# A change to a kernel

A Trainium2 kernel in Tile. Each change is traced through the code before it is run; then its result is given, and at the end why.

## The inputs

From the reference program:

~~~python
D_MODEL = 1024
BATCH = 1
SEQ = 1024
DEPTH = 1
D_HEAD = 64
A_WIDTH = D_MODEL // 4
B_HEADS = (D_MODEL // 2) // D_HEAD
B_WIDTH = B_HEADS * D_HEAD
C_WIDTH = D_MODEL // 4
D_MIX = A_WIDTH + B_WIDTH + C_WIDTH
SPLIT_SIZES = (A_WIDTH, A_WIDTH, A_WIDTH,
               B_WIDTH, B_WIDTH, B_WIDTH,
               C_WIDTH, C_WIDTH)
IN_COLS = sum(SPLIT_SIZES)
DILATED_BRANCHES = ((128, 1), (512, 4), (2048, 16))
BLK = 128
NUM_BUCKETS = 32
MAX_DISTANCE = 2048
SHORT_CONV = 3
CONFORMER_CONV = 31
FFN_CONV = 3
D_FF = ((8 * D_MODEL // 3 + 127) // 128) * 128
EPS = 1e-6
NEG = -1e30
kernel_name = 'hybrid_shortconv_dilatedattn_conformer_trunk'
_drawn_inputs = setup_inputs
def setup_inputs(seed: int = 0) -> dict:
    key = jax.random.key(seed)
    ks = jax.random.split(key, 20)
    f32 = jnp.float32
    def nrm(k, shape, scale):
        return jax.random.normal(k, shape, f32) * scale
    return {
        'x': nrm(ks[0], (BATCH, SEQ, D_MODEL), 1.0),
        'norm_mix_g': 1.0 + nrm(ks[1], (DEPTH, D_MODEL), 0.02),
        'w_in': nrm(ks[2], (DEPTH, D_MODEL, IN_COLS), D_MODEL ** -0.5),
        'conv_a_w': nrm(ks[3], (DEPTH, SHORT_CONV, A_WIDTH), SHORT_CONV ** -0.5),
        'conv_c_w': nrm(ks[4], (DEPTH, CONFORMER_CONV, C_WIDTH), CONFORMER_CONV ** -0.5),
        'conv_c_b': nrm(ks[5], (DEPTH, C_WIDTH), 0.02),
        'ln_c_g': 1.0 + nrm(ks[6], (DEPTH, C_WIDTH), 0.02),
        'ln_c_b': nrm(ks[7], (DEPTH, C_WIDTH), 0.02),
        'out_norm_g': 1.0 + nrm(ks[8], (DEPTH, D_MIX), 0.02),
        'w_out': nrm(ks[9], (DEPTH, D_MIX, D_MODEL), D_MIX ** -0.5),
        'norm_ffn_g': 1.0 + nrm(ks[10], (DEPTH, D_MODEL), 0.02),
        'w_up': nrm(ks[11], (DEPTH, D_MODEL, 2 * D_FF), D_MODEL ** -0.5),
        'conv_f_w': nrm(ks[12], (DEPTH, FFN_CONV, 2 * D_FF), FFN_CONV ** -0.5),
        'w_down': nrm(ks[13], (DEPTH, D_FF, D_MODEL), D_FF ** -0.5),
        'rel_bias': nrm(ks[14], (NUM_BUCKETS, B_HEADS), 0.5),
        'final_g': 1.0 + nrm(ks[15], (D_MODEL,), 0.02),
    }
def setup_inputs(seed=0):
    import zlib
    import numpy as np
    out = dict(_drawn_inputs(seed))
    spreads = {}
    factors = {'conv_c_b': 3.675,
     'ln_c_g': 5.919,
     'ln_c_b': 7.292,
     'out_norm_g': 3.947,
     'norm_ffn_g': 5.157,
     'final_g': 2.867}
    for name, (base, spread) in spreads.items():
        noise = np.random.default_rng([zlib.crc32(name.encode()), seed]).standard_normal(out[name].shape)
        drawn = base * np.exp(spread * noise) if base else spread * noise
        out[name] = __import__('jax').numpy.asarray(drawn.astype(out[name].dtype))
    for name, factor in factors.items():
        out[name] = (out[name] * factor).astype(out[name].dtype)
    return out
~~~

## The kernel

This version passes the check below.

~~~python
from contextlib import ExitStack
import math
import numpy as np
import concourse.bass as bass
import concourse.tile as tile
from concourse import mybir
F32 = mybir.dt.float32
F32R = mybir.dt.float32r
AF = mybir.ActivationFunctionType
ALU = mybir.AluOpType
P = 128
S = 1024
D = 1024
KT = D // P
TT = S // P
NH = 8
DFF = 2816
FT = DFF // P
EPS = 1e-6
NB = 32
MAXD = 2048
L = 1152
OFF = {}
_o = 0
for _n, _w in (("g1", 8), ("gout", 8), ("g2", 8), ("gf", 8), ("cwa", 6), ("cwc", 62),
               ("cbc", 2), ("lng", 2), ("lnb", 2), ("cwf", 3 * 44), ("eps", 1)):
    OFF[_n] = _o
    _o += _w
NPAR = _o
def body(tc, x_t, par, cst, rel, oneh, nlnc, wc, w_cols, wv, w_out, w_up, w_down, out):
    nc = tc.nc
    es = ExitStack()
    V, A, G, T = nc.vector, nc.scalar, nc.gpsimd, nc.tensor
    def pool(name, side=None, space=None, bufs=1):
        kw = dict(name=name, bufs=bufs)
        if space is not None:
            kw["space"] = space
        if side is not None:
            kw["side"] = side
        if space != bass.MemoryType.DRAM:
            kw["reuse_waits"] = "tile"
        cm = tc.tile_pool(**kw)
        return cm, cm.__enter__()
    def close(*cms):
        for cm in cms:
            cm.__exit__(None, None, None)
    PS = bass.MemoryType.PSUM
    ms = tc.manual_schedule(engines={mybir.EngineType.PE})
    ms.__enter__()
    c_dr, dr = pool("dr", space=bass.MemoryType.DRAM)
    c_const, const = pool("const", "left")
    c_w, wp = pool("w", "right")
    def f(ap):
        return ap.bitcast(F32)
    def split(src, hi, lo, lo_eng, g=None):
        if g is None:
            cp = A.copy(hi, src)
            lo_eng.tensor_tensor(out=lo, in0=src, in1=f(hi), op=ALU.subtract)
        else:
            cp = A.activation(out=hi, in_=src, func=AF.Copy, scale=g)
            V.scalar_tensor_tensor(out=lo, in0=src, scalar=g, in1=f(hi), op0=ALU.mult, op1=ALU.subtract)
        return cp
    def load_w(src, pl=None, lo_eng=None):
        pl = pl or wp
        raw = wp.tile([P, 1024], F32, name="w_raw", tag="w_raw", bufs=2)
        nc.sync.dma_start(out=raw, in_=src)
        nb = 2 if pl is wp else 3
        hi = pl.tile([P, 1024], F32R, name="w_hi", tag="w_hi", bufs=nb)
        lo = pl.tile([P, 1024], F32R, name="w_lo", tag="w_lo", bufs=nb)
        split(raw, hi, lo, lo_eng or G)
        return hi, lo
    def mm3(ps, whi, wlo, xhi, xlo, start, stop):
        T.matmul(ps, whi, xhi, start=start, stop=False)
        T.matmul(ps, whi, xlo, start=False, stop=False)
        T.matmul(ps, wlo, xhi, start=False, stop=stop)
    pr = const.tile([P, NPAR], F32, name="pr")
    nc.scalar.dma_start(out=pr, in_=par)
    ident = const.tile([P, P], F32, name="ident")
    ones = const.tile([P, 1], F32, name="ones")
    V.memset(ones, 1.0)
    def col(name, i):
        return pr[:, OFF[name] + i:OFF[name] + i + 1]
    def stat_mm(psum, sq, nt, tag="mm"):
        st = psum.tile([P, 8], F32, name="st_ps", tag=tag)
        for t in range(nt):
            T.matmul(st[:, t:t + 1], sq[:, t * P:(t + 1) * P], ones, start=True, stop=True)
        return st
    def stat_fin(st, scale, eps, nt):
        c = const.tile([P, 8], F32, name="st_c", tag="st_c", bufs=4)
        if eps is None:
            V.tensor_scalar(out=c[:, :nt], in0=st[:, :nt], scalar1=scale, scalar2=None, op0=ALU.mult)
        else:
            V.tensor_scalar(out=c[:, :nt], in0=st[:, :nt], scalar1=scale, scalar2=eps,
                            op0=ALU.mult, op1=ALU.add)
            A.activation(out=c[:, :nt], in_=c[:, :nt], func=AF.Sqrt)
            V.reciprocal(out=c[:, :nt], in_=c[:, :nt])
        return c
    n_scr = [0]
    def bcast_rows(psum, c, nrow, pl, tag="mm"):
        tp = psum.tile([P, P], F32, name="tr_ps", tag=tag)
        T.transpose(out=tp[:nrow, :], in_=c[:, :nrow], identity=ident)
        r = pl.tile([16, P], F32, name="tr_r", tag="tr_r", bufs=2)
        V.tensor_copy(r[:nrow], tp[:nrow, :])
        n_scr[0] += 1
        d = dr.tile([nrow, P], F32, name=f"scr{n_scr[0]}")
        nc.sync.dma_start(out=d, in_=r[:nrow])
        return d
    def row_to(d, dst):
        nc.sync.dma_start(out=dst, in_=d.rearrange("(o a) b -> o (a b)", o=1).broadcast_to([P, S]))
    def bcast(psum, c, dst, tag="mm"):
        row_to(bcast_rows(psum, c, 8, const, tag), dst)
    class Rows:
        def __init__(self, sq, scale):
            self.sq, self.scale = sq, scale
        def sums(self):
            self.ps = mmt("rows")
            for t in range(8):
                T.matmul(self.ps[:, t:t + 1], self.sq[:, t * P:(t + 1) * P], ones, start=True, stop=True)
            self.c = stat_fin(self.ps, self.scale, EPS, 8)
        def rows(self, dst):
            for t in range(8):
                T.matmul(self.ps[:, t * P:(t + 1) * P], self.c[:, t:t + 1].broadcast_to([P, P]), ident,
                         start=True, stop=True)
            A.copy(dst, self.ps)
    c_mm, mm = pool("mm", space=PS, bufs=4)
    def mmt(name):
        return mm.tile([P, 1024], F32, name=name, tag="mm")
    c_y, yp = pool("y", "right")
    yb = [yp.tile([P, S], F32, name=f"yb{i}") for i in range(4)]
    c_x, xp = pool("xg", "right")
    xh, xl = {}, {}
    for k in (4, 5, 6, 7, 0, 1, 2, 3):
        xh[k] = xp.tile([P, S], F32R, name=f"xh{k}")
        xl[k] = xp.tile([P, S], F32R, name=f"xl{k}")
    r1b = xp.tile([P, S], F32, name="r1b")
    c_a0, a0 = pool("a0", "left")
    c_ev, ev = pool("ev", "left")
    yc = [ev.tile([P, S], F32, name=f"yc{i}") for i in range(2)]
    def evt(name):
        return ev.tile([P, 1054], F32, name=name, tag="ev", bufs=6)
    acc = evt("acc")
    grp = [mmt(f"c{i}") for i in range(3)]
    grp_mm = []
    def group(k, hi, lo):
        for i in range(3):
            b = (k % 2) * 384 + i * P
            for h in range(2):
                hs = slice(h * 512, (h + 1) * 512)
                mm3(grp[i][:, hs], hi[:, b:b + P], lo[:, b:b + P], xh[k][:, hs], xl[k][:, hs],
                    k == 0, k == KT - 1)
    for k in range(KT):
        xr = yb[k] if k < 4 else (yc[k - 4] if k < 6 else a0.tile([P, S], F32, name="g", tag="g", bufs=2))
        xs = x_t[k * P:(k + 1) * P, :]
        cuts = [(0, 512), (512, 1024)] if k == 0 else [(0, 1024)]
        a, b = cuts[0]
        nc.sync.dma_start(out=xr[:, a:b], in_=xs[:, a:b])
        if k % 2 == 0:
            raw = wp.tile([P, 1024], F32, name="w_raw", tag="w_raw", bufs=2)
            hi = wp.tile([P, 1024], F32R, name="w_hi", tag="w_hi", bufs=2)
            lo = wp.tile([P, 1024], F32R, name="w_lo", tag="w_lo", bufs=2)
            for q in (k, k + 1):
                b = slice((q - k) * 384, (q - k) * 384 + 384)
                nc.sync.dma_start(out=raw[:, b], in_=wc[q])
                split(raw[:, b], hi[:, b], lo[:, b], G)
                if q == 0:
                    nc.sync.dma_start(out=xr[:, 512:], in_=xs[:, 512:])
        if k == 1:
            nc.scalar.dma_start(out=ident, in_=cst)
        for a, b in cuts:
            split(xr[:, a:b], xh[k][:, a:b], xl[k][:, a:b], V, col("g1", k))
        sq = acc if k == 0 else evt("sq")
        A.activation(out=sq[:, :S], in_=xr, func=AF.Square)
        if k:
            V.tensor_tensor(out=acc[:, :S], in0=acc[:, :S], in1=sq[:, :S], op=ALU.add)
        grp_mm.append((k, hi, lo))
        if k == 5:
            for q in grp_mm:
                group(*q)
            grp_mm = []
        if k == 7:
            r1c = stat_fin(stat_mm(mm, acc, 8), 1.0 / D, EPS, 8)
            r1col = const.tile([P, 8], F32, name="r1col")
            V.tensor_copy(r1col, r1c)
            group(*grp_mm[0])
            bcast(mm, r1col, r1b)
            group(*grp_mm[1])
    hooks = {}
    def proj(i, name):
        hi, lo = load_w(w_cols[i])
        ps = mmt(name)
        for k in range(KT):
            for h in range(2):
                hs = slice(h * 512, (h + 1) * 512)
                ks = slice(k * P, (k + 1) * P)
                mm3(ps[:, hs], hi[:, ks], lo[:, ks], xh[k][:, hs], xl[k][:, hs], k == 0, k == KT - 1)
            for fn in hooks.pop(k, ()):
                fn()
        return ps
    def hook(k, fn):
        hooks.setdefault(k, []).append(fn)
    def stat_hook(sq, scale, eps, k0, k1, then):
        box = {}
        def first():
            box["c"] = stat_fin(stat_mm(mm, sq, 8), scale, eps, 8)
        hook(k0, first)
        hook(k1, lambda: then(bcast_rows(mm, box["c"], 8, const)))
    u = [evt("u0"), None]
    PADC = 30
    def c_val(i, ps):
        G.memset(u[i][:, :PADC], 0.0)
        V.tensor_tensor(out=u[i][:, PADC:PADC + S], in0=ps, in1=r1b, op=ALU.mult)
    def c_gate(i, ps):
        t = evt("gt")
        V.tensor_tensor(out=t[:, :S], in0=ps, in1=r1b, op=ALU.mult)
        A.activation(out=t[:, :S], in_=t[:, :S], func=AF.Sigmoid)
        V.tensor_tensor(out=u[i][:, PADC:PADC + S], in0=u[i][:, PADC:PADC + S], in1=t[:, :S], op=ALU.mult)
    def c_conv(i, taps):
        for j in taps:
            if j == 30:
                A.activation(out=yc[i], in_=u[i][:, PADC:PADC + S], func=AF.Identity,
                             scale=col("cwc", 30 * 2 + i), bias=col("cbc", i))
            else:
                V.scalar_tensor_tensor(out=yc[i], in0=u[i][:, j:j + S], scalar=col("cwc", j * 2 + i), in1=yc[i],
                                       op0=ALU.mult, op1=ALU.add)
    ps_g1 = proj(0, "cg1")
    c_val(0, grp[0])
    c_gate(0, grp[1])
    u[1] = evt("u1")
    c_val(1, grp[2])
    c_gate(1, ps_g1)
    vd = dr.tile([TT, P, NH * P], F32, name="vd")
    vps = [mmt(f"v{i}") for i in range(4)]
    for k in range(KT):
        if k % 2 == 0:
            raw = wp.tile([P, 1024], F32, name="w_raw", tag="w_raw", bufs=2)
            nc.sync.dma_start(out=raw.rearrange("p (b c) -> p b c", b=2),
                              in_=wv[k:k + 2].rearrange("b p c -> p b c"))
            hi = wp.tile([P, 1024], F32R, name="w_hi", tag="w_hi", bufs=2)
            lo = wp.tile([P, 1024], F32R, name="w_lo", tag="w_lo", bufs=2)
            split(raw, hi, lo, G)
        b = slice((k % 2) * 512, (k % 2) * 512 + 512)
        for t in range(TT):
            ts = slice(t * P, (t + 1) * P)
            mm3(vps[t // 2][:, (t % 2) * 512:(t % 2) * 512 + 512],
                xh[k][:, ts], xl[k][:, ts], hi[:, b], lo[:, b], k == 0, k == KT - 1)
    conv = [(i, j) for j in range(30, -1, -1) for i in (0, 1)]
    NFREE = 30
    for i, j in conv[:NFREE]:
        c_conv(i, (j,))
    for t0 in range(0, TT, 2):
        vts = []
        for t in (t0, t0 + 1):
            pv = vps[t0 // 2][:, (t % 2) * 512:(t % 2) * 512 + 512].rearrange("p (h c) -> p h c", c=64)
            vt = ev.tile([P, 8, 2, 64], F32R, name="vt", tag="fr", bufs=6)
            A.activation(out=vt[:, :, 0, :], in_=pv, func=AF.Copy, scale=r1col[:, t:t + 1])
            vts.append((t, pv, vt))
        for t, pv, vt in vts:
            vlast = V.scalar_tensor_tensor(out=vt[:, :, 1, :], in0=pv, scalar=r1col[:, t:t + 1],
                                           in1=f(vt[:, :, 0, :]), op0=ALU.mult, op1=ALU.subtract)
            nc.sync.dma_start(out=vd[t], in_=f(vt.rearrange("p h e c -> p (h e c)")))
    def conv_rest(n):
        with tc.issue_after(vlast.ins):
            for i, j in conv[cpos[0]:cpos[0] + n]:
                c_conv(i, (j,))
        cpos[0] += n
    cpos = [NFREE]
    fs = dr.tile([NH, P, L], F32, name="fs")
    rel_t = evt("rel_t")[:, :P]
    V.memset(rel_t, 0.0)
    nc.scalar.dma_start(out=rel_t[:NB, :NH], in_=rel)
    def strip_load(oq, lo_, w):
        nc.scalar.dma_start(out=oq[:, :w], in_=oneh[:, lo_:lo_ + w])
        nc.scalar.dma_start(out=oq[:NH, 512:512 + w], in_=nlnc[:, lo_:lo_ + w])
    def bias_strip(oq, lo_, w):
        fps = mmt("fps")
        if w < 512:
            strip_load(oq, lo_, w)
        T.matmul(fps[:, :w], rel_t, oq[:, :w], start=True, stop=True)
        V.scalar_tensor_tensor(out=oq[:NH, 512:512 + w], in0=fps[:NH, :w], scalar=-1.0,
                               in1=oq[:NH, 512:512 + w], op0=ALU.mult, op1=ALU.add)
        nc.scalar.dma_start(out=fs[:, :, lo_:lo_ + w],
                            in_=oq[:NH, 512:512 + w].rearrange("h (o l) -> h o l", o=1).broadcast_to([NH, P, w]))
    strip_load(yb[2], 0, 512)
    strip_load(yb[3], 512, 512)
    def sumsq(tiles, pl_tile):
        a = pl_tile("ss_a")
        for i, t in enumerate(tiles):
            if i == 0:
                A.activation(out=a[:, :S], in_=t, func=AF.Square)
            else:
                s = pl_tile("ss_s")
                A.activation(out=s[:, :S], in_=t, func=AF.Square)
                V.tensor_tensor(out=a[:, :S], in0=a[:, :S], in1=s[:, :S], op=ALU.add)
        return a
    qk = [dr.tile([2, P, S], F32, name=f"qk{i}") for i in range(8)]
    def proj_qk(i, pos, tmp=None):
        ps = proj(pos, "qk")
        t = tmp[0] if tmp else evt("qt")
        if i < 4:
            V.scalar_tensor_tensor(out=t[:, :S], in0=ps, scalar=-0.125, in1=r1b, op0=ALU.mult, op1=ALU.mult)
        else:
            V.tensor_tensor(out=t[:, :S], in0=ps, in1=r1b, op=ALU.mult)
        if tmp:
            hi, lo = tmp[1:]
        else:
            hi = ev.tile([P, S], F32R, name="q_hi", tag="fr", bufs=6)
            lo = ev.tile([P, S], F32R, name="q_lo", tag="fr", bufs=6)
        split(t[:, :S], hi, lo, V)
        nc.sync.dma_start(out=qk[i][0], in_=f(hi))
        nc.sync.dma_start(out=qk[i][1], in_=f(lo))
    yd = [dr.tile([2, P, S], F32, name=f"yd{i}") for i in range(4)]
    def a_gate(i):
        t = evt("ah")
        V.tensor_tensor(out=t[:, :S], in0=proj(1 + 3 * i, "ah"), in1=r1b, op=ALU.mult)
        G.tensor_tensor(out=t[:, :S], in0=t[:, :S], in1=r1b, op=ALU.mult)
        return t
    def a_conv(i, t):
        pd = evt("pd")
        G.memset(pd[:, :2], 0.0)
        V.tensor_tensor(out=pd[:, 2:2 + S], in0=proj(2 + 3 * i, "ac"), in1=t[:, :S], op=ALU.mult)
        A.activation(out=t[:, :S], in_=pd[:, 2:2 + S], func=AF.Copy, scale=col("cwa", 2 * 2 + i))
        for j in (1, 0):
            V.scalar_tensor_tensor(out=t[:, :S], in0=pd[:, j:j + S], scalar=col("cwa", j * 2 + i),
                                   in1=t[:, :S], op0=ALU.mult, op1=ALU.add)
        G.tensor_tensor(out=t[:, :S], in0=t[:, :S], in1=r1b, op=ALU.mult)
    def a_out(i, t):
        V.tensor_tensor(out=yb[i], in0=proj(3 + 3 * i, "ab"), in1=t[:, :S], op=ALU.mult)
    conv_rest(7)
    t0 = a_gate(0)
    conv_rest(6)
    hook(3, lambda: bias_strip(yb[2], 0, 512))
    hook(5, lambda: bias_strip(yb[3], 512, 512))
    a_conv(0, t0)
    hook(5, lambda: bias_strip(yb[2], 1024, 128))
    conv_rest(6)
    a_out(0, t0)
    conv_rest(100)
    lna = evt("ln_a")
    V.tensor_tensor(out=lna[:, :S], in0=yc[0], in1=yc[1], op=ALU.add)
    t1 = a_gate(1)
    lnm = evt("ln_m")
    stat_hook(lna, 1.0 / 256, None, 4, 6, lambda d: row_to(d, lnm[:, :S]))
    a_conv(1, t1)
    for i in (0, 1):
        V.tensor_tensor(out=yc[i], in0=yc[i], in1=lnm[:, :S], op=ALU.subtract)
    a = sumsq(yc, evt)
    lnr = evt("ln_r")
    stat_hook(a, 1.0 / 256, EPS, 5, 7, lambda d: row_to(d, lnr[:, :S]))
    a_out(1, t1)
    aa = sumsq(yb[:2], evt)
    def norm(tiles, o, rb):
        for i, t in enumerate(tiles):
            V.scalar_tensor_tensor(out=t, in0=t, scalar=col("gout", o + i), in1=rb[:, :S],
                                   op0=ALU.mult, op1=ALU.mult)
            hi = ev.tile([P, S], F32R, name="q_hi", tag="fr", bufs=6)
            lo = ev.tile([P, S], F32R, name="q_lo", tag="fr", bufs=6)
            split(t, hi, lo, V)
            nc.sync.dma_start(out=yd[o % 4 + i][0], in_=f(hi))
            nc.sync.dma_start(out=yd[o % 4 + i][1], in_=f(lo))
    rba = evt("gn_r")
    stat_hook(aa, 1.0 / 256, EPS, 4, 6, lambda d: row_to(d, rba[:, :S]))
    proj_qk(0, 7)
    for i in (0, 1):
        V.scalar_tensor_tensor(out=yc[i], in0=yc[i], scalar=col("lng", i), in1=lnr[:, :S],
                               op0=ALU.mult, op1=ALU.mult)
        A.activation(out=yc[i], in_=yc[i], func=AF.Silu, bias=col("lnb", i))
    ac = sumsq(yc, evt)
    norm(yb[:2], 0, rba)
    rbc = evt("gn_r")
    stat_hook(ac, 1.0 / 256, EPS, 3, 5, lambda d: row_to(d, rbc[:, :S]))
    proj_qk(4, 8)
    norm(yc, 6, rbc)
    proj_qk(1, 9)
    proj_qk(5, 10, (yb[2], yb[3].bitcast(F32R), yb[2].bitcast(F32R)))
    close(c_ev, c_mm)
    c_a1, a1 = pool("a1", "left")
    pss = {}
    for n, bufs in (("S", 1), ("L", 1), ("T", 2), ("V", 2), ("F", 1)):
        pss[n] = pool("ps" + n, space=PS, bufs=bufs)
    psS, psL, psT, psV, psF = (pss[n][1] for n in "SLTVF")
    def load_head(h):
        j, s = h // 2, (h % 2) * 64
        sa = a0.tile([P, S], F32R, name="sa", tag="sa", bufs=2)
        sb = a0.tile([P, S], F32R, name="sb", tag="sb", bufs=2)
        sm = a0.tile([P, S], F32R, name="sm", tag="sm", bufs=2)
        g = a0.tile([P, S], F32, name="g", tag="g", bufs=2)
        vv = a0.tile([P, TT, P], F32R, name="vv", tag="vv", bufs=2)
        for dst, src in ((sa, qk[j][0:1]), (sb, qk[j][1:2])):
            G.dma_start(out=dst, in_=src[:, s:s + 64, :].broadcast_to([2, 64, S]))
        G.dma_start(out=sm, in_=qk[4 + j][:, s:s + 64, :])
        fv = fs[h].rearrange("p l -> (p l)")[127:127 + P * (L - 1)].rearrange("(p l) -> p l", p=P)
        nc.sync.dma_start(out=g, in_=fv[:, :S])
        G.dma_start(out=vv, in_=vd[:, :, h * P:(h + 1) * P].rearrange("t p c -> p t c"))
        return sa, sb, sm, g, vv
    NPT = 3
    pth = [a1.tile([P, 4 * P], F32R, name=f"pth{i}") for i in range(NPT)]
    ptl = [a1.tile([P, 4 * P], F32R, name=f"ptl{i}") for i in range(NPT)]
    NPZ = 2
    pzh = [a1.tile([P, 4 * P], F32R, name=f"pzh{i}") for i in range(NPZ)]
    pzl = [a1.tile([P, 4 * P], F32R, name=f"pzl{i}") for i in range(NPZ)]
    for t in pzh + pzl:
        V.memset(f(t[:, :P]), 0.0)
    cnt = {"pt": 0, "pz": 0}
    den = [a1.tile([P, 16], F32, name=f"den{j}") for j in range(4)]
    mn = a1.tile([P, 64], F32, name="mn")
    SEG = {0: [256], 1: [256], 2: [384], 3: [512], 4: [512, 256], 5: [512, 256], 6: [512, 384], 7: [512, 512]}
    heads = {0: load_head(0), 1: load_head(1)}
    mark = {}
    def score(h, qi):
        sa, sb, sm, g, _ = heads[h]
        n = (qi + 1) * P
        if qi < 4:
            ps = psS.tile([P, 512], F32, name="s_ps", tag="s_ps")
        else:
            ps = psL.tile([P, 1024], F32, name="l_ps", tag="l_ps")
        o = 0
        for w in SEG[qi]:
            T.matmul(ps[:, o:o + w], sa[:, qi * P:(qi + 1) * P], sm[:, o:o + w], start=True, stop=False)
            T.matmul(ps[:, o:o + w], sb[:, qi * P:(qi + 1) * P], sm[:, o:o + w], start=False, stop=True)
            o += w
        p = a1.tile([P, (qi // 2 + 1) * 256], F32, name=f"p{qi // 2}", tag=f"p{qi // 2}", bufs=2)
        ix = h * 8 + qi
        m0 = 896 - P * qi
        V.tensor_tensor_reduce(out=p[:, :n], in0=ps[:, :n], in1=g[:, m0:m0 + n], op0=ALU.add, op1=ALU.min,
                               scale=1.0, scalar=3e38, accum_out=mn[:, ix:ix + 1])
        dc = (h % 2) * 8 + qi
        mark["exp"] = A.activation(out=p[:, :n], in_=p[:, :n], func=AF.Exp, scale=-1.0, bias=mn[:, ix:ix + 1],
                     accum_out=den[h // 2][:, dc:dc + 1])
        return p
    pvt = {}
    def t_chunk(h, pi, k0):
        p0, p1 = prob.get((h, 2 * pi)), prob.get((h, 2 * pi + 1))
        last = k0 == 2 * pi
        bl = [(p0, k0), (p1, k0)] + ([] if last else [(p0, k0 + 1)]) + [(p1, k0 + 1)]
        tp = psT.tile([P, 512], F32, name="t_ps", tag="t_ps")
        for i, (p, kj) in enumerate(bl):
            T.transpose(out=tp[:, i * P:(i + 1) * P], in_=p[:, kj * P:(kj + 1) * P], identity=ident)
        n = len(bl) * P
        if last:
            i = cnt["pz"] % NPZ
            cnt["pz"] += 1
            th, tl, o = pzh[i], pzl[i], P
        else:
            i = cnt["pt"] % NPT
            cnt["pt"] += 1
            th, tl, o = pth[i], ptl[i], 0
        mark[pi, k0] = A.copy(th[:, o:o + n], tp[:, :n])
        mark["v", pi, k0] = V.tensor_tensor(out=tl[:, o:o + n], in0=tp[:, :n], in1=f(th[:, o:o + n]), op=ALU.subtract)
        return h, pi, k0, th, tl
    def pv_chunk(h, pi, k0, th, tl):
        nk = 2 * pi + 2
        last = k0 == 2 * pi
        if pi % 2 == 0 and k0 == 0:
            pvt[h] = psV.tile([P, 512], F32, name="pv_ps", tag="pv_ps")
        ov = pvt[h][:, (pi % 2) * 256:(pi % 2) * 256 + 256]
        vv = heads[h][4]
        for kj in (k0, k0 + 1):
            w = vv[:, kj, :]
            for ii, t in enumerate((th, tl)):
                if not last:
                    r = t[:, (kj - k0) * 256:(kj - k0) * 256 + 256]
                elif kj == k0:
                    r = t[:, P:3 * P]
                else:
                    z = t[:, :P]
                    r = bass.AP(tensor=z.tensor, offset=z.offset, ap=[z.ap[0], [3 * P, 2], [1, P]])
                T.matmul(ov, w, r, start=(kj == 0 and ii == 0), stop=(kj == nk - 1 and ii == 1))
        if pi % 2 == 1 and last:
            pv = pvt[h]
            s, o = (0, 64) if h % 2 == 0 else (64, 0)
            tmp = a1.tile([P, 512], F32, name="pv_t", tag="pv_t", bufs=2)
            A.copy(tmp[s:s + 64, :], pv[o:o + 64, :])
            hs = slice((pi // 2) * 512, (pi // 2) * 512 + 512)
            V.tensor_tensor(out=yb[h // 2][s:s + 64, hs], in0=pv[s:s + 64, :], in1=tmp[s:s + 64, :], op=ALU.add)
            if pi == 3 and h % 2 == 1:
                finish_pair(h // 2)
    def pair_den(j):
        V.reciprocal(out=den[j], in_=den[j])
        d = bcast_rows(psS, den[j], 16, const, tag="s_ps")
        rb = a1.tile([P, S], F32, name="rden", tag="rden", bufs=1)
        for z in range(2):
            nc.sync.dma_start(out=rb[z * 64:(z + 1) * 64, :],
                              in_=d[z * 8:(z + 1) * 8].rearrange("(o a) b -> o (a b)", o=1).broadcast_to([64, S]))
        return rb
    def finish_pair(j):
        V.tensor_tensor(out=yb[j], in0=yb[j], in1=rden.pop(j), op=ALU.mult)
    rden = {}
    def more_qk():
        for i, pos in ((2, 11), (6, 12), (3, 13), (7, 14)):
            whi, wlo = load_w(w_cols[pos])
            for h in range(2):
                hs = slice(h * 512, (h + 1) * 512)
                ps = psF.tile([P, 512], F32, name="f_ps", tag="f_ps")
                for k in range(KT):
                    ks = slice(k * P, (k + 1) * P)
                    mm3(ps, whi[:, ks], wlo[:, ks], xh[k][:, hs], xl[k][:, hs], k == 0, k == KT - 1)
                    if k < KT - 1:
                        yield 1
                t = a1.tile([P, 512], F32, name="f_t", tag="f_t", bufs=1)
                if i < 4:
                    V.scalar_tensor_tensor(out=t, in0=ps, scalar=-0.125, in1=r1b[:, hs], op0=ALU.mult, op1=ALU.mult)
                else:
                    V.tensor_tensor(out=t, in0=ps, in1=r1b[:, hs], op=ALU.mult)
                hi = a1.tile([P, 512], F32R, name="f_hi", tag="f_hi", bufs=1)
                lo = a1.tile([P, 512], F32R, name="f_lo", tag="f_lo", bufs=1)
                split(t, hi, lo, G)
                nc.sync.dma_start(out=qk[i][0][:, hs], in_=f(hi))
                nc.sync.dma_start(out=qk[i][1][:, hs], in_=f(lo))
                yield 2
    yh, yl = [None] * 8, [None] * 8
    xp2 = []
    later = {}
    AC, BB = (0, 1, 6, 7), (2, 3, 4, 5)
    def load_half(i, pl=None):
        raw = wp.tile([P, 1024], F32, name="w_raw", tag="w_raw", bufs=2)
        nc.sync.dma_start(out=raw[:, :512], in_=w_out[i])
        if pl is not None:
            whi, wlo = pl.tile([P, 512], F32R, name="w3_hi"), pl.tile([P, 512], F32R, name="w3_lo")
        else:
            whi = wp.tile([P, 1024], F32R, name="w_hi", tag="w_hi", bufs=2)
            wlo = wp.tile([P, 1024], F32R, name="w_lo", tag="w_lo", bufs=2)
        mark["w"] = split(raw[:, :512], whi[:, :512], wlo[:, :512], G)
        return whi, wlo
    def out_ac():
        close(c_x)
        later["xp"], px = pool("xp", "right")
        later["yac"], pa = pool("yac", "right")
        for i in AC:
            yh[i] = pa.tile([P, S], F32R, name=f"yh{i}")
            yl[i] = pa.tile([P, S], F32R, name=f"yl{i}")
        for d in range(8):
            xp2.append(px.tile([P, S], F32, name=f"xp{d}"))
        for i in AC:
            for e, t in enumerate((yh[i], yl[i])):
                G.dma_start(out=t, in_=yd[i % 4][e])
            yield 0
        nxt = load_half(0)
        for d in range(8):
            whi, wlo = nxt
            if d < 7:
                nxt = load_half(2 * d + 2)
            with tc.issue_after(mark["w"].ins):
                for q in ((0, 1) if d == 0 else (d + 1,) if d < 7 else ()):
                    nc.scalar.dma_start(out=xp2[q], in_=x_t[q * P:(q + 1) * P, :])
            for h in range(2):
                hs = slice(h * 512, (h + 1) * 512)
                ps = psF.tile([P, 512], F32, name="f_ps", tag="f_ps")
                for n, k in enumerate(AC):
                    ks = slice(n * P, (n + 1) * P)
                    mm3(ps, whi[:, ks], wlo[:, ks], yh[k][:, hs], yl[k][:, hs], n == 0, n == 3)
                    if n < 3:
                        yield 1
                V.tensor_tensor(out=xp2[d][:, hs], in0=ps, in1=xp2[d][:, hs], op=ALU.add)
                yield 2
    def both():
        yield from more_qk()
        yield from out_ac()
    fill = both()
    state = {"credit": 0.0, "cool": 0}
    def slot(rate, cap=2):
        state["credit"] += rate
        if state["cool"]:
            state["cool"] -= 1
            return
        for _ in range(cap):
            if state["credit"] < 1:
                return
            state["credit"] -= 1
            if next(fill, 0) != 1:
                state["cool"] = COOL
                return
    prob = {}
    chunks = [(h, pi, k0) for h in range(NH) for pi in range(4) for k0 in range(0, 2 * pi + 2, 2)]
    LAG, RATE, COOL = 2, 0.82, 1
    due = {}
    for i, (h, pi, k0) in enumerate(chunks):
        if k0 == 0:
            a = 4 if pi == 0 else 3
            due.setdefault(max(i - a, -1), []).append((h, 2 * pi))
            due.setdefault(max(i - a + 1, -1), []).append((h, 2 * pi + 1))
    def emit_scores(i):
        for h, qi in due.get(i, ()):
            prob[h, qi] = score(h, qi)
            if i < 0:
                slot(1)
    emit_scores(-1)
    pend = []
    for i, ch in enumerate(chunks):
        emit_scores(i)
        slot(RATE)
        pend.append(t_chunk(*ch))
        if ch[1:] == (3, 2) and ch[0] % 2 == 1:
            rden[ch[0] // 2] = pair_den(ch[0] // 2)
        slot(RATE)
        if len(pend) > LAG:
            pv_chunk(*pend.pop(0))
        if i % 10 == 3 and 10 < i < 70:
            heads[i // 10 + 1] = load_head(i // 10 + 1)
    for q in pend:
        pv_chunk(*q)
    for _ in fill:
        pass
    close(*(cm for cm, _ in reversed(list(pss.values()))))
    c_mm, mm = pool("mm3", space=PS, bufs=4)
    close(c_a1, c_a0)
    c_h, hp = pool("h2", "left")
    hh_ = [hp.tile([P, S], F32R, name=f"hh{k}") for k in range(KT)]
    hl_ = [hp.tile([P, S], F32R, name=f"hl{k}") for k in range(KT)]
    r2b = hp.tile([P, S], F32, name="r2b")
    c_e3, e3 = pool("e3", "left")
    close(later["yac"])
    c_yb, ybp = pool("ybl", "right")
    rbb = e3.tile([P, S], F32, name="rbb")
    acc2 = e3.tile([P, S], F32, name="acc2")
    for j in range(4):
        yh[2 + j] = ybp.tile([P, S], F32R, name=f"yh{2 + j}")
        yl[2 + j] = ybp.tile([P, S], F32R, name=f"yl{2 + j}")
        g = 3, (2, 6, 6, 6)[j]
        with tc.issue_after(mark[g].ins), tc.issue_after(mark["v", *g].ins):
            split(yb[j], yh[2 + j], yl[2 + j], V, col("gout", 2 + j))
    ssb = None
    for j in range(4):
        s_ = e3.tile([P, S], F32, name="sq2", tag="sq2", bufs=2)
        A.activation(out=s_, in_=yb[j], func=AF.Square)
        if ssb is None:
            ssb = s_
        else:
            V.tensor_tensor(out=ssb, in0=ssb, in1=s_, op=ALU.add)
    x2d = [dr.tile([P, S], F32, name=f"x2d{d}") for d in range(8)]
    def ob_post(d, ps):
        xb = e3.tile([P, S], F32, name="xb2", tag="xb2", bufs=2)
        V.tensor_tensor(out=xb, in0=ps, in1=rbb, op=ALU.mult)
        G.tensor_tensor(out=xb, in0=xb, in1=xp2[d], op=ALU.add)
        nc.sync.dma_start(out=x2d[d], in_=xb)
        split(xb, hh_[d], hl_[d], V, col("g2", d))
        if d == 0:
            A.activation(out=acc2, in_=xb, func=AF.Square)
        else:
            sq = e3.tile([P, S], F32, name="sq2", tag="sq2", bufs=2)
            A.activation(out=sq, in_=xb, func=AF.Square)
            V.tensor_tensor(out=acc2, in0=acc2, in1=sq, op=ALU.add)
    wt, obp = {}, {}
    def ob(d, ns):
        if d not in wt:
            wt[d] = load_half(2 * d + 1, e3 if d == 2 else None)
            obp[d] = mmt("ob")
        for n in ns:
            k = BB[n]
            ks = slice(n * P, (n + 1) * P)
            for h in range(2):
                hs = slice(h * 512, (h + 1) * 512)
                mm3(obp[d][:, hs], wt[d][0][:, ks], wt[d][1][:, ks], yh[k][:, hs], yl[k][:, hs], n == 0, n == 3)
    rb = Rows(ssb, 1.0 / 512)
    ob(0, (0, 1, 2))
    ob(1, (0, 1, 2))
    ob(0, (3,))
    ob(1, (3,))
    ob(2, (0, 1))
    rb.sums()
    ob(2, (2,))
    rb.rows(rbb)
    ob_post(0, obp[0])
    ob_post(1, obp[1])
    ob(2, (3,))
    ob_post(2, obp[2])
    for d in range(3, 8):
        ob(d, (0, 1, 2, 3))
        ob_post(d, obp[d])
    close(c_e3, c_yb, later["xp"], c_y)
    c_act, ap_ = pool("act", "right")
    act = [ap_.tile([P, S], F32, name=f"act{j}") for j in range(FT)]
    c_ea, eap = pool("ea", "right")
    c_u, up = pool("u", "left")
    NU = 2
    ut = [up.tile([P, S + 2], F32, name=f"ut{i}") for i in range(NU)]
    for t in ut:
        G.memset(t[:, :2], 0.0)
    iu = [0]
    def up_mm(ps, w, k):
        for h in range(2):
            hs = slice(h * 512, (h + 1) * 512)
            kk = slice(k * P, (k + 1) * P)
            mm3(ps[:, hs], w[0][:, kk], w[1][:, kk], hh_[k][:, hs], hl_[k][:, hs], k == 0, k == KT - 1)
    def up_post(ps, m):
        t = ut[iu[0] % NU]
        iu[0] += 1
        V.tensor_tensor(out=t[:, 2:], in0=ps, in1=r2b, op=ALU.mult)
        c = up.tile([P, S], F32, name="cv", tag="cv", bufs=2)
        A.activation(out=c, in_=t[:, 2:], func=AF.Copy, scale=col("cwf", 2 * 44 + m))
        for j in (1, 0):
            V.scalar_tensor_tensor(out=c, in0=t[:, j:j + S], scalar=col("cwf", j * 44 + m), in1=c,
                                   op0=ALU.mult, op1=ALU.add)
        return c
    def up_tail(j, pg, pl_):
        cg = up_post(pg, j)
        A.activation(out=cg, in_=cg, func=AF.Silu)
        cv = up_post(pl_, FT + j)
        V.tensor_tensor(out=act[j], in0=cg, in1=cv, op=ALU.mult)
    r2 = Rows(acc2, 1.0 / D)
    for j in range(FT):
        wg, wl_ = load_w(w_up[2 * j]), load_w(w_up[2 * j + 1])
        pg, pl_ = mmt("pg"), mmt("pl")
        if j == 0:
            for ks in (range(4), range(4, 8)):
                for ps, w in ((pg, wg), (pl_, wl_)):
                    for k in ks:
                        up_mm(ps, w, k)
                        if ps is pl_ and k == 4:
                            r2.sums()
                        if ps is pl_ and k == 5:
                            r2.rows(r2b)
        else:
            for k in range(KT):
                up_mm(pg, wg, k)
            if j == 1:
                up_tail(0, *hold)
            for k in range(KT):
                up_mm(pl_, wl_, k)
        if j == 0:
            hold = pg, pl_
        else:
            up_tail(j, pg, pl_)
    close(c_u, c_h, c_mm)
    c_dn, dn = pool("dn", "left")
    c_dp, dps = pool("dps", space=PS)
    LAG = 3
    NBUF = LAG + 1
    def wd_tiles(kt, h):
        hs = slice(h * 512, (h + 1) * 512)
        raw = wp.tile([P, D], F32, name="w_raw", tag="w_raw", bufs=2)
        nc.sync.dma_start(out=raw, in_=w_down[kt * P:(kt + 1) * P, :])
        early = h == 0 and kt < 2
        pl, tg, nb = (wp, "w", 2) if early else (dn, "wd", NBUF)
        wh = pl.tile([P, D], F32R, name=f"{tg}_hi", tag=f"{tg}_hi", bufs=nb)
        wl = pl.tile([P, D], F32R, name=f"{tg}_lo", tag=f"{tg}_lo", bufs=nb)
        split(raw, wh, wl, V if kt % 4 == 3 or early else G)
        pl, nb = (eap, 1) if h == 0 and kt == 0 else (dn, NBUF)
        ah = pl.tile([P, 512], F32R, name="a_hi", tag="a_hi", bufs=nb)
        al = pl.tile([P, 512], F32R, name="a_lo", tag="a_lo", bufs=nb)
        split(act[kt][:, hs], ah, al, G if h == 0 and kt == 1 else V)
        return wh, wl, ah, al
    class Final:
        def __init__(self, h, o, n, pool):
            self.h, self.o, self.n, self.pool = h, o, n, pool
            self.x, self.sq = [], None
            self.acc = dn.tile([P, 512], F32, name="acc3", tag="acc3", bufs=2)
        def post(self, d, ps):
            o, n = self.o, self.n
            t = x3[d][:, o:o + n]
            V.tensor_tensor(out=t, in0=ps[:, o:o + n], in1=t, op=ALU.add)
            if d == 0:
                A.activation(out=self.acc[:, :n], in_=t, func=AF.Square)
            else:
                sq = dn.tile([P, 512], F32, name="sq3", tag="sq3", bufs=2)
                A.activation(out=sq[:, :n], in_=t, func=AF.Square)
                if d < 7:
                    V.tensor_tensor(out=self.acc[:, :n], in0=self.acc[:, :n], in1=sq[:, :n], op=ALU.add)
                self.sq = sq
            if d in self.pool:
                A.activation(out=t, in_=t, func=AF.Copy, scale=col("gf", d))
            self.x.append(t)
        def sums(self, st):
            nt = self.n // P
            for t in range(nt):
                for i, q in enumerate((self.acc, self.sq)):
                    T.matmul(st[:, t:t + 1], q[:, t * P:(t + 1) * P], ones, start=i == 0, stop=i == 1)
            self.c = stat_fin(st, 1.0 / D, EPS, nt)
        def rows(self, rp):
            n = self.n
            for t in range(n // P):
                T.matmul(rp[:, t * P:(t + 1) * P], self.c[:, t:t + 1].broadcast_to([P, P]), ident,
                         start=True, stop=True)
            self.r3 = dn.tile([P, 512], F32, name="r3", tag="r3", bufs=2)
            A.copy(self.r3[:, :n], rp[:, :n])
        def store(self):
            o, n = self.o + self.h * 512, self.n
            for d in range(8):
                t, r = self.x[d], self.r3[:, :n]
                if d in self.pool:
                    G.tensor_tensor(out=t, in0=t, in1=r, op=ALU.mult)
                else:
                    V.scalar_tensor_tensor(out=t, in0=t, scalar=col("gf", d), in1=r, op0=ALU.mult, op1=ALU.mult)
                nc.sync.dma_start(out=out[d * P:(d + 1) * P, o:o + n], in_=t)
    fin = None
    for h in range(2):
        parts = ((0, 512),) if h == 0 else ((0, 256), (256, 256))
        first, last_ = ((0,), (FT - 1,)) if h == 0 else ((0, FT - LAG), (FT - LAG - 1, FT - 1))
        hs = slice(h * 512, (h + 1) * 512)
        ps = {}
        tiles = {}
        def dmm(d, kt, o=0, n=512):
            if d not in ps:
                ps[d] = dps.tile([P, 512], F32, name=f"d_ps{d}", tag=f"d_ps{d}")
            wh, wl, ah, al = tiles[kt]
            ds = slice(d * P, (d + 1) * P)
            mm3(ps[d][:, o:o + n], wh[:, ds], wl[:, ds], ah[:, o:o + n], al[:, o:o + n], kt in first, kt in last_)
        for kt in range(FT - LAG):
            tiles[kt] = wd_tiles(kt, h)
            for d in range(7):
                dmm(d, kt)
            if kt == 0 and fin is not None:
                p7 = dps.tile([P, 512], F32, name="st3", tag="d_ps7")
                fin.sums(p7)
            if kt == 1 and fin is not None:
                fin.rows(p7)
                fin.store()
            if kt == LAG - 1:
                for q in range(kt + 1):
                    dmm(7, q)
            elif kt >= LAG:
                dmm(7, kt)
        for kt in range(FT - LAG, FT):
            tiles[kt] = wd_tiles(kt, h)
        x3 = [dn.tile([P, 512], F32, name=f"x3_{d}", tag=f"x3_{d}") for d in range(8)]
        for d in range(8):
            nc.sync.dma_start(out=x3[d], in_=x2d[d][:, hs])
        if h:
            for d in range(8):
                V.tensor_tensor(out=x3[d], in0=ps[d], in1=x3[d], op=ALU.add)
        for pt, (o, n) in enumerate(parts):
            cur = Final(h, o, n, range(8) if h and not pt else (2, 5))
            for d in range(8):
                for kt in range(FT - LAG, FT):
                    dmm(d, kt, o, n)
                cur.post(d, ps[d])
                if pt and d == 2:
                    fin.sums(ps[0])
                if pt and d == 4:
                    fin.rows(ps[1])
                    fin.store()
            if pt:
                cur.sums(ps[0])
            fin = cur
    fin.rows(ps[1])
    fin.store()
    close(c_dp, c_dn, c_ea, c_act, c_w, c_const, c_dr)
    ms.__exit__(None, None, None)
def _consts():
    d = 1023 - np.arange(L)
    dd = np.maximum(d, 0)
    me = NB // 2
    big = me + (np.log(np.maximum(dd, 1) / me) / math.log(MAXD / me) * (NB - me)).astype(np.int64)
    bucket = np.where(dd < me, dd, np.minimum(big, NB - 1))
    oneh = np.zeros((P, L), np.float32)
    oneh[bucket, np.arange(L)] = 1.0
    c = ((d <= 128).astype(int) + ((d % 4 == 0) & (d <= 512)) + (d % 16 == 0)) * (d >= 0)
    nl = np.where(c > 0, -np.log(np.maximum(c, 1)), 1e30).astype(np.float32)
    return oneh, np.ascontiguousarray(np.broadcast_to(nl, (NH, L)))
def _layout(x, norm_mix_g, w_in, conv_a_w, conv_c_w, conv_c_b, ln_c_g, ln_c_b, out_norm_g, w_out,
            norm_ffn_g, w_up, conv_f_w, w_down, rel_bias, final_g):
    asc = np.ascontiguousarray
    def cols(v):
        v = np.asarray(v)
        n = v.shape[-1] // P
        return v.reshape(-1, n, P).transpose(2, 0, 1).reshape(P, -1)
    par = np.concatenate([cols(a) for a in (norm_mix_g[0], out_norm_g[0], norm_ffn_g[0], final_g, conv_a_w[0],
                                            conv_c_w[0], conv_c_b[0], ln_c_g[0], ln_c_b[0], conv_f_w[0])] + [np.full((P, 1), EPS, np.float32)], axis=1)
    def tiles(w):
        n = w.shape[1] // P
        return w.reshape(KT, P, n, P).transpose(2, 1, 0, 3).reshape(n, P, KT * P)
    wi = np.asarray(w_in[0])
    t = tiles(wi)
    first = np.concatenate([wi[:, 2304:2432], wi[:, 2560:2688], wi[:, 2432:2560]], axis=1).reshape(KT, P, 384)
    order = [21] + [0, 4, 2, 1, 5, 3] + [6, 10, 7, 11, 8, 12, 9, 13]
    wu = tiles(np.asarray(w_up[0]))
    wu = wu.reshape(2, FT, P, 1024).transpose(1, 0, 2, 3).reshape(2 * FT, P, 1024)
    oneh, nlnc = _consts()
    wo = tiles(np.asarray(w_out[0])).reshape(KT, P, KT, P)[:, :, [0, 1, 6, 7, 2, 3, 4, 5], :]
    wo = wo.reshape(KT, P, 2, 512).transpose(0, 2, 1, 3).reshape(2 * KT, P, 512)
    return [asc(np.asarray(x)[0].T), asc(par), np.eye(P, dtype=np.float32), asc(rel_bias), oneh, nlnc,
            asc(first), asc(t[order]), asc(wi[:, 1792:2304].reshape(KT, P, 512)),
            asc(wo), asc(wu), asc(w_down[0])]
def kernel(**inputs):
    import concourse.bacc as bacc
    from concourse.bass_utils import run_bass_kernel_spmd
    arrs = _layout(**{k: np.asarray(v) for k, v in inputs.items()})
    nc = bacc.Bacc("TRN2", target_bir_lowering=False, num_devices=1)
    arrays, aps = {}, []
    for i, a in enumerate(arrs):
        arrays[f"in{i}"] = a
        aps.append(nc.dram_tensor(f"in{i}", a.shape, mybir.dt.from_np(a.dtype), kind="ExternalInput").ap())
    aps.append(nc.dram_tensor("out_0_dram", (D, S), F32, kind="ExternalOutput").ap())
    with tile.TileContext(nc, schedule_with_timeline_sim=True) as tc:
        body(tc, *aps)
    r = run_bass_kernel_spmd(nc, [arrays], core_ids=[0])
    return np.ascontiguousarray(r.results[0]["out_0_dram"].T)[None]
~~~

## The check

Each version is built for the chip and then run in the instruction-level simulator with its race detector on. The run must end, and the outputs must be finite and agree with the reference within bounds. A version can fail by a data race, a semaphore race, a deadlock, NaN or inf, wrong values, a read of memory that it has not written, or a refusal by the build. The simulator fills memory that was never written with NaN and refuses most reads of bytes that still belong to an earlier tile. Tile gives a tile its slot at its first write; tiles of one tag take their slots in the order in which the code first writes them, while other ready work may be reordered; a deadlock over slots is found when the kernel is built.

## Change 1, to the kernel above

~~~diff
--- before.py
+++ after.py
@@ -184,7 +184,7 @@
             group(*grp_mm[0])
             bcast(mm, r1col, r1b)
             group(*grp_mm[1])
-    hooks = {}
+    hooks, step = {}, [0]
     def proj(i, name):
         hi, lo = load_w(w_cols[i])
         ps = mmt(name)
@@ -193,11 +193,12 @@
                 hs = slice(h * 512, (h + 1) * 512)
                 ks = slice(k * P, (k + 1) * P)
                 mm3(ps[:, hs], hi[:, ks], lo[:, ks], xh[k][:, hs], xl[k][:, hs], k == 0, k == KT - 1)
-            for fn in hooks.pop(k, ()):
+            for fn in hooks.pop(step[0], ()):
                 fn()
+            step[0] += 1
         return ps
     def hook(k, fn):
-        hooks.setdefault(k, []).append(fn)
+        hooks.setdefault(step[0] + k, []).append(fn)
     def stat_hook(sq, scale, eps, k0, k1, then):
         box = {}
         def first():
@@ -339,13 +340,13 @@
     V.tensor_tensor(out=lna[:, :S], in0=yc[0], in1=yc[1], op=ALU.add)
     t1 = a_gate(1)
     lnm = evt("ln_m")
-    stat_hook(lna, 1.0 / 256, None, 4, 6, lambda d: row_to(d, lnm[:, :S]))
+    stat_hook(lna, 1.0 / 256, None, 6, 8, lambda d: row_to(d, lnm[:, :S]))
     a_conv(1, t1)
     for i in (0, 1):
         V.tensor_tensor(out=yc[i], in0=yc[i], in1=lnm[:, :S], op=ALU.subtract)
     a = sumsq(yc, evt)
     lnr = evt("ln_r")
-    stat_hook(a, 1.0 / 256, EPS, 5, 7, lambda d: row_to(d, lnr[:, :S]))
+    stat_hook(a, 1.0 / 256, EPS, 9, 11, lambda d: row_to(d, lnr[:, :S]))
     a_out(1, t1)
     aa = sumsq(yb[:2], evt)
     def norm(tiles, o, rb):
@@ -367,7 +368,7 @@
     ac = sumsq(yc, evt)
     norm(yb[:2], 0, rba)
     rbc = evt("gn_r")
-    stat_hook(ac, 1.0 / 256, EPS, 3, 5, lambda d: row_to(d, rbc[:, :S]))
+    stat_hook(ac, 1.0 / 256, EPS, 4, 6, lambda d: row_to(d, rbc[:, :S]))
     proj_qk(4, 8)
     norm(yc, 6, rbc)
     proj_qk(1, 9)
~~~

### Trace

1. The diff, in order.
   - Hunk 1: `hooks, step = {}, [0]` adds a counter shared by all `proj` calls. It is Python state only.
   - Hunk 2: `proj` pops `hooks.pop(step[0], ())` and then adds 1 to the counter. `hook` files under `step[0] + k`. This decides where hooked code is emitted: the `mm` PSUM tiles (tag `mm`, 4 buffers), the `st_c` and `tr_r` tiles, the DRAM scratch tiles, and the DMA into an `ev` tile.
   - Hunk 3: the mean statistic of `lna`, filling `lnm`, moves from (4, 6) to (6, 8). The variance statistic of `a`, filling `lnr`, moves from (5, 7) to (9, 11).
   - Hunk 4: the statistic of `ac`, filling `rbc`, moves from (3, 5) to (4, 6).
   - No shape, bank width, pool size or `bufs` value changes.

2. Counter arithmetic. Each `proj` runs `for k in range(KT)` with KT = 8. With the counter at s on entry, pops take keys s, s+1, ..., s+7, and the counter leaves at s+8. A hook filed at s with offset k below 8 fires in the next `proj` at trip k, exactly as before. Offset 8 fires at trip 0 of the `proj` after that, and offset 11 at its trip 3. The pop comes before the increment, so offset 0 would fire on trip 0. The counter has no off-by-one fault.

3. Are the unchanged hooks still placed as before? The `proj` calls, in order, start at these counts:
   - `proj(0)`: 0
   - `a_gate(0)`: 8
   - `a_conv(0)`: 16
   - `a_out(0)`: 24
   - `a_gate(1)`: 32
   - `a_conv(1)`: 40
   - `a_out(1)`: 48
   - `proj_qk(0)`: 56
   - `proj_qk(4)`: 64
   - `proj_qk(1)`: 72
   - `proj_qk(5)`: 80

   The V section and `conv_rest` call no `proj`. `hook(3, ...)` and `hook(5, ...)` for strips 0 and 512 are filed at 16, so they fire at 19 and 21 inside `a_conv(0)`. The third strip is filed at 24 and fires at 29 inside `a_out(0)`. All three match the old placement, and `strip_load(yb[2], ...)` and `strip_load(yb[3], ...)` are emitted ahead of them. This closes.

4. The `lnm` hook. `t1 = a_gate(1)` consumes 32 to 39, so the counter is 40 when `stat_hook(lna, 1.0 / 256, None, 6, 8, ...)` runs. `first` is filed at 46 and the `then` lambda at 48. Next comes `a_conv(1, t1)`, whose only `proj` is `proj(2 + 3 * i, "ac")` with i = 1, on trips 40 to 47. At 46 `first` emits `stat_mm` on `lna` and `stat_fin`. The last trip pops key 47, which is empty, and leaves the counter at 48. Key 48 has not been popped when `a_conv` returns.

5. Is `lnm` written anywhere else before its reader? Its creation is `lnm = evt("ln_m")`, which writes nothing. The only writer is `row_to(d, lnm[:, :S])`, a `nc.sync.dma_start(out=dst, ...)` inside the lambda at key 48. Directly after `a_conv(1, t1)` stands
   `V.tensor_tensor(out=yc[i], in0=yc[i], in1=lnm[:, :S], op=ALU.subtract)` for i = 0 and 1. No `proj` lies between. Both subtractions are therefore emitted while `lnm` has no write at all.

6. Could Tile reorder the DMA in front of the subtraction? Dependencies follow the accesses in the order the code makes them. The read comes first and the write later, so the relation is write-after-read: the DMA would have to wait for the subtraction, and nothing makes the subtraction wait for the DMA. In the old version offset 6 fired at trip 6 of `a_conv(1)`, ahead of the read. The suspicion is confirmed: `in1=lnm[:, :S]` is a read before any write.

7. What would the bytes hold? A tile gets its slot at its first write, so at this read `lnm` has no slot of its own by a write. Tag `ev` has six buffers that have already served `acc`, `sq`, `u0`, `gt`, `rel_t` and others. If any address were resolved, those bytes would be an earlier tile's or never written. Either way the fault is a read of memory that this version has not written, met at the build or at the first such instruction. NaN spreading or wrong numbers could only come after it.

8. Deadlock as the first failure? The late write at 48 falls in `a_out(1)`, after `a = sumsq(yc, evt)` has first-written `ss_a` and `ss_s`. Tag order has `ln_m` created before these, so the order of first writes also departs from the order of creation. The stated rule is that first writes follow the order in which the code writes them, so this alone closes no cycle. The unwritten read stands ahead of it in the code.

9. The `lnr` hook. It is filed after `a_conv(1)` at counter 48 with offsets 9 and 11, giving 57 and 59. Those are trips 1 and 3 of `proj_qk(0, 7)`. Its reader is `in1=lnr[:, :S]` in the loop after `proj_qk(0, 7)` returns at 64, so the write comes first. `a` is an `ev` tile held until 57. Between it and that point the code creates `ln_r`, `ab`'s inputs, `aa`'s pair and `gn_r`. `lnr` itself is now first written at 59.

10. Ring pressure on `ev` from that delay. Live around 56 are `a`, `aa`, then `lnr` and `rba` when written, and `qt` after the `proj`. `t1` has its last use in `a_out(1)` and `ss_s` in its own addition. The peak is about five of six, so no cycle shows here. `rba` is filed at 56 with (4, 6), fires at 60 and 62, and is read in `norm(yb[:2], 0, rba)` after 64. This closes.

11. Interleaving of the two statistics in `proj_qk(0)`: firsts at 57 and 60, thens at 59 and 62. Each `stat_hook` call has its own `box`, so no `c` is overwritten. `st_c` has 4 buffers and at most 2 are live. Each `st_ps` and `tr_ps` takes a `mm` tile and is evacuated promptly, while the projection holds one of four. This closes.

12. The `rbc` hook. It is filed at 64 with (4, 6), so it fires at 68 and 70 inside `proj_qk(4, 8)`. It is read by `norm(yc, 6, rbc)` after 72. This closes. No hook is left behind: the last key is 70 and the counter ends at 88.

13. Weighing. The counter works, and three of the four statistics are written before their readers. The mean statistic is not: key 48 fires in `a_out(1)`, one `proj` after the two subtractions that read `lnm`. This holds on every schedule because it is fixed when the code is emitted. The forecast is an unwritten read of `lnm`. Its numerical consequences, or a slot refusal, rank behind it.

Verdict before the run: it reads memory that it has not written, or goes out of bounds (chance of passing: 2 in 100).

### Result

The version read memory that it had not written, or went out of bounds.

~~~text
RuntimeError: Attempt to read data for sbuf tensor ln_m_1020 (id: 101) accessed memory that's potentially conflicting with
  - u1_428 (line 140, 
~~~

## Trying a fix

Steps 4 to 7 found this: the refused read is of `ln_m_1020`, conflicting with `u1_428`; the list after "line 140" is cut. Offset 8 is the fault. A repair must file the write inside `a_conv(1, t1)`; offset 7 suffices and leaves every reader in place.

~~~diff
--- before.py
+++ after.py
@@ -341,5 +341,5 @@
     t1 = a_gate(1)
     lnm = evt("ln_m")
-    stat_hook(lna, 1.0 / 256, None, 6, 8, lambda d: row_to(d, lnm[:, :S]))
+    stat_hook(lna, 1.0 / 256, None, 6, 7, lambda d: row_to(d, lnm[:, :S]))
     a_conv(1, t1)
     for i in (0, 1):
~~~

Keys 46 and 47 both fire before `a_conv(1, t1)` returns, so the subtractions follow the write of `lnm`. The statistic and its transpose are now one trip apart, which dependencies still order. The write of `lnr` at 59 precedes its reader after 64. Tag `ev` holds about five of six tiles there, and `mm` about three of four, so a hidden slot deadlock is the smaller remaining risk. Chance of passing: 91 in 100.

The patched version passed the check.

The run confirms that key 47 precedes both subtractions and that no deadlock follows; it was not run on a chip. The patch cures the fault, giving up the mean's two-trip gap and its key past the `proj` border, while (9, 11) still cross one. "A repair must file the write inside `a_conv(1, t1)`" is false: the readers could move behind key 48. "About five of six" is false: in code order at most three. "About three of four" for `mm` is too high as well: in code order at most two are live, the projection's tile and one `st_ps` or `tr_ps`, since each `st_ps` is read by `stat_fin` before the `tr_ps` of its statistic is written.

## Why change 1 failed

The rule, stated with the check, is that a tile gets its slot at its first write and most reads of an earlier tile's bytes are refused. Before the change, offset 6 fired inside `a_conv(1)`, ahead of the read.

A chip would be harmed by the failing code as written (not run): the mean row is produced after its only readers, so the subtraction takes whatever the slot holds.

The trace in hindsight. The forecast before the first run was right. Steps 4 and 5 decided it. Step 9 is false in "the code creates `ln_r`, `ab`'s inputs": `a_out(1, t1)` creates no `ev` tile; `t1` predates `a`, and "ab" is a `mm` tile. Step 10 is false in "The peak is about five of six": of the five tiles it names, `a` is last read at 57 before `lnr` is written at 59, and `aa` at 60 before `rba` at 62, so in code order at most three, `lnr`, `rba` and `qt`, are live together. The result settles the doubt in step 7 in favour of an earlier tile's bytes. The patched version keeps 57 and 59 for the variance and passes, so those later keys close as steps 9 to 12 conclude.

To carry over. When a deferred callback that fills a tile is moved to a later step, count the keys popped before each reader of that tile and check that the callback's key is among them; otherwise file the callback earlier or move the readers behind it.
